# A change to a kernel

A Trainium2 kernel in raw Bass. Each change is traced through the code before it is run; then its result is given, and at the end why.

## The inputs

From the reference program:

~~~python
D_MODEL = 2048
BATCH = 1
SEQ = 512
DEPTH = 1
CHUNK = 64
D_MIX = D_MODEL
N_ATTN_HEADS = 16
HEAD_DIM = 64
D_ATTN = N_ATTN_HEADS * HEAD_DIM
D_RNN = D_MIX - D_ATTN
N_RNN_BLOCKS = 16
RNN_BLOCK = D_RNN // N_RNN_BLOCKS
RNN_CONV_W = 4
RG_C = 8.0
D_FF = 3 * D_MODEL
FFN_CONV_W = 3
Q_BLOCK = 128
EPS = 1e-6
D_IN = 3 * D_ATTN + N_ATTN_HEADS + 2 * D_RNN
SPLITS = (D_ATTN, 2 * D_ATTN, 3 * D_ATTN, 3 * D_ATTN + N_ATTN_HEADS, 3 * D_ATTN + N_ATTN_HEADS + D_RNN)
kernel_name = "fox_rglru_hymba_sandwich_block"
_drawn_inputs = setup_inputs
def setup_inputs(seed: int = 0) -> dict:
    key = jax.random.key(seed)
    ks = jax.random.split(key, 24)
    f32 = jnp.float32
    nrm = lambda k, shape, s: jax.random.normal(k, shape, f32) * s
    gain = lambda k, shape: 1.0 + 0.02 * jax.random.normal(k, shape, f32)
    L = DEPTH
    u = jax.random.uniform(ks[10], (L, D_RNN), f32, 0.9, 0.999)
    a0 = u ** (1.0 / RG_C)
    rg_lambda = jnp.log(a0) - jnp.log1p(-a0)
    return {
        "x": jax.random.normal(ks[0], (BATCH, SEQ, D_MODEL), f32),
        "norm_mix_pre": gain(ks[1], (L, D_MODEL)),
        "w_in": nrm(ks[2], (L, D_MODEL, D_IN), D_MODEL ** -0.5),
        "b_forget": 2.0 + 0.5 * jax.random.normal(ks[3], (L, N_ATTN_HEADS), f32),
        "conv_rnn_w": nrm(ks[4], (L, RNN_CONV_W, D_RNN), RNN_CONV_W ** -0.5),
        "conv_rnn_b": nrm(ks[5], (L, D_RNN), 0.01),
        "w_rg_a": nrm(ks[6], (L, N_RNN_BLOCKS, RNN_BLOCK, RNN_BLOCK), RNN_BLOCK ** -0.5),
        "b_rg_a": nrm(ks[7], (L, D_RNN), 0.01),
        "w_rg_x": nrm(ks[8], (L, N_RNN_BLOCKS, RNN_BLOCK, RNN_BLOCK), RNN_BLOCK ** -0.5),
        "b_rg_x": nrm(ks[9], (L, D_RNN), 0.01),
        "rg_lambda": rg_lambda,
        "norm_attn_out": gain(ks[11], (L, D_ATTN)),
        "norm_rnn_out": gain(ks[12], (L, D_RNN)),
        "w_out": nrm(ks[13], (L, D_MIX, D_MODEL), D_MIX ** -0.5),
        "norm_mix_post": gain(ks[14], (L, D_MODEL)),
        "norm_ffn_pre": gain(ks[15], (L, D_MODEL)),
        "w_gate": nrm(ks[16], (L, D_MODEL, D_FF), D_MODEL ** -0.5),
        "w_up": nrm(ks[17], (L, D_MODEL, D_FF), D_MODEL ** -0.5),
        "conv_ffn_w": nrm(ks[18], (L, FFN_CONV_W, D_FF), FFN_CONV_W ** -0.5),
        "conv_ffn_b": nrm(ks[19], (L, D_FF), 0.01),
        "w_down": nrm(ks[20], (L, D_FF, D_MODEL), D_FF ** -0.5),
        "norm_ffn_post": gain(ks[21], (L, D_MODEL)),
    }
def setup_inputs(seed=0):
    import zlib
    import numpy as np
    out = dict(_drawn_inputs(seed))
    spreads = {}
    factors = {'b_rg_a': 26.838,
     'b_rg_x': 8.0,
     'norm_attn_out': 16.333,
     'norm_rnn_out': 17.232,
     'norm_mix_post': 3.389,
     'norm_ffn_pre': 3.309,
     'conv_ffn_b': 22.862,
     'norm_ffn_post': 16.402}
    for name, (base, spread) in spreads.items():
        noise = np.random.default_rng([zlib.crc32(name.encode()), seed]).standard_normal(out[name].shape)
        drawn = base * np.exp(spread * noise) if base else spread * noise
        out[name] = __import__('jax').numpy.asarray(drawn.astype(out[name].dtype))
    for name, factor in factors.items():
        out[name] = (out[name] * factor).astype(out[name].dtype)
    return out
~~~

## The kernel

This version passes the check below. Parts that the changes do not touch are left out, as marked.

~~~python
from contextlib import ExitStack
import concourse.bass as bass
from concourse import mybir
F32 = mybir.dt.float32
F32R = mybir.dt.float32r
ALU = mybir.AluOpType
ACT = mybir.ActivationFunctionType
AXX = mybir.AxisListType.X
P = 128
S = 512
D = 2048
KT = D // P
# ... lines 13 to 18 left out
QT = S // P
UK = 8
UW = UK * P
# ... lines 22 to 30 left out
NS = FT - PLAIN
# ... lines 32 to 41 left out
ND = CH * PAIRS_OUT
# ... lines 43 to 52 left out
def splits(i, n):
    return N_FAST + 7 * i + n + 1 - sum(1 for j, left in UNSPLIT.items() for m in left if (j, m) <= (i, n))
# ... lines 55 to 84 left out
def word(t):
    return t.bitcast(F32)
# ... lines 87 to 103 left out
def block_kernel(nc, xT, par_d, weights, gate_w, out):
    negc_d = nc.dram_tensor("negc", [2 * NP, S], F32, kind="Internal").ap()
    t_d = nc.dram_tensor("t_spill", [CH, 7, P, CK * HS], F32, kind="Internal").ap()
    s_d = nc.dram_tensor("w_sums", [ND, 2, P, UW], F32, kind="Internal").ap()
    y_d = nc.dram_tensor("y_parts", [KT, P, S], F32, kind="Internal").ap()
    with ExitStack() as ctx:
# ... lines 110 to 118 left out
        cols = sb("cols", [2, QT])
# ... lines 120 to 169 left out
        gw_hi = sb_in(mix, "gw_hi", [2, P], F32R)
        gw_lo = sb_in(mix, "gw_lo", [2, P], F32R)
        stats = sb_in(mix, "stats", [3, QT])
        lam4 = sb_in(mix, "lam4", [NP])
        lam8 = sb_in(mix, "lam8", [NP])
        lt = sb_in(mix, "lt", [6, NP])
        mask = sb_in(mix, "mask", [P])
        acc_b = sb_in(mix, "acc_b", [S])
        mix.close()
        y_low = sm[0:HD, 0:2 * S].rearrange("p (e s) -> p e s", e=2)
        f_raw = ev[:].rearrange("p (k n) -> p k n", n=32)
        f_w = pt_hi[0][:, 0:2 * S].rearrange("p (k a n) -> p k a n", a=2, n=32)
        f_x, f_e, f_s, f_z, f_p = [w1[:, 64 * i:64 * i + 64] for i in range(5)]
        start = ExitStack()
        x_sb = sb_in(start, "x_sb", [KT, S])
        start.close()
        outp = ExitStack()
        sb_in(outp, "y_t_place", [KT, S])
        og = sb_in(outp, "og", [KT, S])
        x1 = sb_in(outp, "x1", [KT, S])
        rms_a = sb_in(outp, "rms_a", [S])
        rms_b = sb_in(outp, "rms_b", [S])
        o1 = sb_in(outp, "o1", [S])
        o2 = sb_in(outp, "o2", [S])
        outp.close()
        spare = ExitStack()
        sb_in(spare, "y_and_og_place", [2 * KT * S - 2 * S + 16])
        w_3 = sb_in(spare, "w_3", [2, UW], F32R)
        spare.close()
        plain = ExitStack()
        tsum_f32 = sb_in(plain, "tsum_f32", [4, 2, UK, HS])
        plain.close()
        ffn = ExitStack()
        tsum = sb_in(ffn, "tsum", [4, 2, UK, HS], F32R)
        raw_s1 = sb_in(ffn, "raw_s1", [2, UW])
        raw_a22 = sb_in(ffn, "raw_a22", [UW])
        pv = sb_in(ffn, "pv", [HS])
        y_rest = sb_in(ffn, "y_rest", [S])
        sb_in(ffn, "rest_of_x1_7", [UW - HS - S])
        raw_s3 = sb_in(ffn, "raw_s3", [UW])
        raw_s24 = sb_in(ffn, "raw_s24", [UW])
        sb_in(ffn, "line_of_2", [LINE // 4])
        w_2 = sb_in(ffn, "w_2", [2, UW], F32R)
        gb = sb_in(ffn, "gb", [S + 2])
        cv = sb_in(ffn, "cv", [S])
        up = sb_in(ffn, "up", [S])
        h_out = sb_in(ffn, "h_out", [2, S])
        p1 = sb_in(ffn, "p1", [HS])
        pu = sb_in(ffn, "pu", [HS])
        ffn.close()
        names = """par_landed hi_done split_done unit_used consts_set zeros_set
            act_hi_done act_split sq_done sq_added sums_cleared sum_done std_done rms_set
            wf_landed wf_hi_done wf_split f_done f_low_done f_taken f_ready f_exp negc_ready negc_stored negc_spread negc_copied
            negc_landed lam_negabs lam_exp lam_ready
            gw_landed gw_hi_done gw_split q_taken q_hi_done q_split k_taken k_hi_done k_split
            v_taken vt_done v_hi_done v_split x_taken xc_done xc_hi_done xc_split g_taken gel_done
            s_taken max_done exp_done probs_ready pt_done pt_hi_done pt_split pv_done ylo_done ya_taken
            gates_done gates_taken gate_funcs yr_done ysq_done ynorm_ready wo_taken o_done osq_done osum_ready
            res_landed og_scaled x1_done x1_stored x1sq_done x1sum_ready
            gate_taken tap_done conv_done gelu_done h_done x1_gained t_formed t_hi_done t_split
            a11_landed a12_landed a22_landed s3_half s3_landed s2_done s4_done
            p1_copied pu_done pw_done c22_done c11_taken c12_done c21_done
# ... lines 232 to 238 stand in the diff
         act_hi_done, act_split, sq_done, sq_added, sums_cleared, sum_done, std_done, rms_set,
         wf_landed, wf_hi_done, wf_split, f_done, f_low_done, f_taken, f_ready, f_exp,
         negc_ready, negc_stored, negc_spread, negc_copied,
         negc_landed, lam_negabs, lam_exp, lam_ready,
         gw_landed, gw_hi_done, gw_split, q_taken, q_hi_done, q_split, k_taken, k_hi_done, k_split,
         v_taken, vt_done, v_hi_done, v_split, x_taken, xc_done, xc_hi_done, xc_split, g_taken, gel_done,
         s_taken, max_done, exp_done, probs_ready, pt_done, pt_hi_done, pt_split, pv_done, ylo_done, ya_taken,
         gates_done, gates_taken, gate_funcs, yr_done, ysq_done, ynorm_ready,
         wo_taken, o_done, osq_done, osum_ready,
         res_landed, og_scaled, x1_done, x1_stored, x1sq_done, x1sum_ready,
         gate_taken, tap_done, conv_done, gelu_done, h_done, x1_gained, t_formed,
         t_hi_done, t_split,
         a11_landed, a12_landed, a22_landed, s3_half, s3_landed, s2_done, s4_done,
         p1_copied, pu_done, pw_done, c22_done, c11_taken, c12_done, c21_done,
# ... lines 253 to 259 stand in the diff
        x_landed = [sem(f"x_landed{c}") for c in range(len(X_CHUNKS))]
        raw_landed = [sem(f"raw_landed{s}") for s in range(2)]
        qk_done = [sem(f"qk_done{e}") for e in range(2)]
        s1_half = [sem(f"s1_half{s}") for s in range(2)]
        s1_landed = [sem(f"s1_landed{s}") for s in range(2)]
        t_landed = [sem(f"t_landed{n}") for n in range(7)]
        y_stored = [sem(f"y_stored{n}") for n in range(2)]
        y_back = [sem(f"y_back{n}") for n in range(2)]
        def wait_s1(eng, i):
            if i < NS:
                eng.wait_ge(s1_landed[i % 2], i // 2 * 16 + 16)
            else:
                eng.wait_ge(s1_half[i % 2], i // 2 * 16 + 16)
        def wait_s3(eng, i):
            if i < NS:
                eng.wait_ge(s3_landed, 16 * i + 16)
            else:
                eng.wait_ge(s3_half, 16 * i + 16)
        def col(name, i=0):
            c = COLS[name] + i
            return par[:, c:c + 1] if isinstance(c, int) else par[:, bass.ds(c, 1)]
        def tile_of(t, i, part=slice(0, P)):
            return t[part, i] if isinstance(i, int) else t[part, bass.ds(i, 1), :].rearrange("p a s -> p (a s)")
        def one_col(t, i):
            return t[:, i:i + 1] if isinstance(i, int) else t[:, bass.ds(i, 1)]
        def flat(t):
            return t[:].rearrange("p a s -> p (a s)")
        def by_head(bank):
            return bank[:].rearrange("p (j e d) -> p j e d", j=QT, e=2)
        def k_tiles(t):
            return t.rearrange("p (a b n) -> p a b n", b=2, n=P)
        def w_slot(q):
            k = (q + 2) % 3
            return (k_tiles(w_2[:, 0]), k_tiles(w_2[:, 1])) if k == 2 else (w_hi[k], w_lo[k])
        w3_hi, w3_lo = k_tiles(w_3[:, 0]), k_tiles(w_3[:, 1])
        def act_quadrant(r, n):
            c = slice(HS * n, HS * n + HS)
            return [a[:, UK * r:UK * r + UK, c] for a in (act_hi, act_lo, act_hi_f32, act_lo_f32)]
        def t_slot(t):
            return tsum[:, t, 0], tsum[:, t, 1], tsum_f32[:, t, 0], tsum_f32[:, t, 1]
        P00, P01, P10, P11 = [act_quadrant(r, n) for r in range(2) for n in range(2)]
        T0, T1, T2, T3 = [t_slot(t) for t in range(4)]
        OPERANDS = ((P00, T0, T1, T2, P10, P11, T3), (P01, P00, T0, T1, T2, P10, P11), (T3, P01, P00, T0, T1, T2, P10),
                    (P11, T3, P01, P00, T0, T1, P10))
        def operand(i, n):
            return OPERANDS[0 if i < NS else 1 + (i - NS) // PAIRS_OUT][n]
        def t_free_after(c, n):
            last = N_FAST + 7 * (NS - 1 + PAIRS_OUT * c)
            if n == 0:
                return last - 7 if c else N_FAST
            return last + 7 if c == CH - 1 and n == 6 else last + n
        t2_flat = tsum_f32[:, 2].rearrange("p a k n -> p (a k n)")
        Y_TILES = [gb[:, 0:S], cv[:], up[:], sq[:, 0]] + [t2_flat[:, S * t:S * t + S] for t in range(8)] + [
            h_out[:, 0], h_out[:, 1], y_rest[:], rms[:]]
        Y_STAGE = ((rms[:], y_rest[:]), (h_out[:, 0], h_out[:, 1]))
        def x1_place(t):
            return (P11, T3)[t // 8][2 + t // 4 % 2][:, t % 4 * 2:t % 4 * 2 + 2]
        def in_two(t):
            return t.rearrange("p (a n) -> p a n", n=HS)
        def down_weights(i, r, kh):
            c, o = (i - NS) // PAIRS_OUT, (i - NS) % PAIRS_OUT
            u, n = U_DOWN + o // 2 * PER_GROUP + CK * c, o % 2 * 2 * P + r * P
            return weights[u:u + CK].rearrange("u p (t n) -> t p u n", t=2)[kh][:, :, n:n + P]
# ... lines 323 to 330 left out
        def _(sp):
# ... lines 332 to 335 left out
            def opening_unit(m):
                c = m * 2 * P
                if m > 1:
                    sp.wait_ge(split_done, m - 1)
# ... lines 340 to 362 left out
            for n, w in enumerate(FIRST_ORDER, OPENING):
                sp.wait_ge(split_done, n - 1)
                sp.dma_start(raw[:, n % 2], weights[U_MIX + w]).then_inc(raw_landed[n % 2], 16)
            with sp.Fori(1, NP) as p:
                for i, w in enumerate(PAIR_ORDER):
                    sp.wait_ge(split_done, p * PER_PAIR + (i - 1))
                    sp.dma_start(raw[:, i % 2], weights[bass.ds(p * PER_PAIR + (U_MIX + w), 1)].rearrange(
                        "a p n -> p (a n)")).then_inc(raw_landed[i % 2], 16)
            for c, parts in enumerate(OUT_PARTS):
                sp.wait_ge(split_done, N_OUT + c - 1)
# ... lines 373 to 377 left out
            def whole_units(t0, t1):
                with sp.Fori(t0, t1) as t:
                    for s in range(2):
                        sp.wait_ge(split_done, t * 2 + (s - 1))
# ... lines 382 to 384 left out
            for m in range(OPEN):
                s, half, c = m % 2, m // 4, m % 4 * 2 * P
                four = weights[U_FF:U_FF + OPEN].rearrange("(i h) p n -> h p i n", h=2)[half][:, :, c:c + 2 * P]
                sp.wait_ge(split_done, N_FF + m - 1)
                sp.dma_start(raw[:, s].rearrange("p (i n) -> p i n", i=4), four).then_inc(raw_landed[s], 16)
            whole_units((N_FF + OPEN) // 2, N_FAST // 2)
            def weights_read(i, n):
                if split_here(i, n):
                    sp.wait_ge(split_done, splits(i, n))
# ... lines 394 to 397 left out
            for i in range(NF):
# ... lines 399 to 407 left out
                else:
                    sp.dma_start(raw_s1[:, i % 2], s_d[i - NS, 0]).then_inc(s1_half[i % 2], 16)
# ... lines 410 to 412 left out
                else:
                    sp.wait_ge(split_done, N_FAST - 1)
# ... lines 415 to 424 left out
                else:
                    sp.dma_start(raw_s3[:], s_d[i - NS, 1]).then_inc(s3_half, 16)
# ... lines 427 to 429 left out
                else:
                    sp.wait_ge(split_done, N_FAST)
# ... lines 432 to 443 left out
            for t in range(KT):
                sp.wait_ge(x1_stored, 16 * KT)
                sp.wait_ge(unit_used, N_FAST + 7 * (NF - 1) + 1 + t // 8)
                sp.dma_start(x1_place(t), in_two(out[:, t])).then_inc(x1_back, 16)
            for t in range(KT):
                if t in ADD_BY_DVE:
                    sp.wait_ge(taken_d, 1 + ADD_BY_DVE.index(t))
                else:
                    sp.wait_ge(taken_p, 1 + [k for k in range(KT) if k not in ADD_BY_DVE].index(t))
# ... lines 453 to 455 left out
        def _(pool):
# ... lines 457 to 479 left out
            def copy_for_sums(n):
                for k in range(2):
                    pool.dma_start(in_k(s_d[n, k]), down_weights(NS + n, 1, 0)).then_inc(s_copied, 16)
            def add_for_sums(n):
                pool.wait_ge(s_copied, 32 * n + 32)
                pool.dma_start(in_k(s_d[n, 0]), down_weights(NS + n, 1, 1), accum_op=ALU.add).then_inc(s_added, 16)
                pool.dma_start(in_k(s_d[n, 1]), down_weights(NS + n, 0, 0), accum_op=ALU.add).then_inc(s_added, 16)
# ... lines 487 to 505 left out
            def store_pair(m):
                pool.wait_ge(h_done, 2 * m + 2)
                c, k = m // CK, slice(m % CK * HS, m % CK * HS + HS)
                pool.dma_start(t_d[c, 2:4, :, k].rearrange("a p n -> p a n"), in_two(h_out[:, 1])).then_inc(to_stored, 16)
                pool.wait_ge(te_ready, m + 1)
                pool.dma_start(t_d[c, 0:2, :, k].rearrange("a p n -> p a n"), in_two(h_out[:, 0])).then_inc(te_stored, 16)
# ... lines 512 to 514 left out
                pool.dma_start(t_d[c, 5, :, k], qb).then_inc(tq_stored, 16)
            def store_t3(m):
                pool.wait_ge(t3_ready, m + 1)
                c, k = m // CK, slice(m % CK * HS, m % CK * HS + HS)
                pool.dma_start(t_d[c, 6, :, k], h_out[:, 1, 0:HS]).then_inc(t3_stored, 16)
            def store_after(j):
                if j % 2:
                    store_pair(j // 2)
                elif j:
                    store_t3(j // 2 - 1)
            def load_t(c, n):
                pool.wait_ge(unit_used, t_free_after(c, n))
                m = CK * (c + 1)
                for stored_t, each in ((to_stored, 16), (te_stored, 16), (tq_stored, 32), (t3_stored, 16)):
                    pool.wait_ge(stored_t, each * m)
                pool.dma_start(operand(NS + PAIRS_OUT * c, n)[3], t_d[c, T_PLACE[n]].rearrange("p (k n) -> p k n", n=HS)).then_inc(t_landed[n], 16)
            def store_y(i):
                n = i - NS
                for done in (c11_taken, c12_done, c22_done, c21_done):
                    pool.wait_ge(done, i + 1)
                if n == PAIRS_OUT:
                    for e in range(2):
                        pool.wait_ge(y_stored[e], 16 * PAIRS_OUT)
                for half in range(2):
                    t = n % PAIRS_OUT * 2 + half
                    if n < PAIRS_OUT:
                        pool.dma_start(y_d[t], Y_STAGE[n % 2][half]).then_inc(y_stored[n % 2], 16)
                    else:
                        pool.dma_start(y_d[t], Y_STAGE[n % 2][half], accum_op=ALU.add).then_inc(y_stored[n % 2], 16)
            def load_y(t):
                pool.dma_start(Y_TILES[t], y_d[t]).then_inc(y_back[t // 2 % 2 if t < 4 else 0], 16)
            def load_first_y():
                pool.wait_ge(h_done, FT)
                pool.wait_ge(tq_stored, 32 * HT)
                pool.wait_ge(y_stored[0], 16 * PAIRS_OUT + 64)
                pool.wait_ge(y_stored[1], 16 * PAIRS_OUT + 32)
                for t in range(4):
                    load_y(t)
            def load_other_y():
                pool.wait_ge(unit_used, N_FAST + 7 * (NS + 2 * PAIRS_OUT - 1) + 6)
                pool.wait_ge(pu_done, NS + 2 * PAIRS_OUT + 1)
                for e in range(2):
                    pool.wait_ge(y_stored[e], 32 * PAIRS_OUT)
                for t in range(4, KT):
                    load_y(t)
            def add_to_s1(i):
                pool.wait_ge(s1_half[i % 2], i // 2 * 16 + 16)
                pool.dma_start(raw_s1[:, i % 2], weights[U_FF + 4 * (PLAIN + i) + 3], accum_op=ALU.add).then_inc(
                    s1_landed[i % 2], 16)
            def add_to_s3(i):
                pool.wait_ge(s3_half, 16 * i + 16)
                pool.dma_start(raw_s3[:], weights[U_FF + 4 * (PLAIN + i)], accum_op=ALU.add).then_inc(s3_landed, 16)
            for j in range(PLAIN - 2):
                store_after(j)
            add_to_s1(0)
            add_to_s3(0)
            store_after(PLAIN - 2)
            add_to_s1(1)
            for i in range(NF):
                c, o = (i + 1 - NS) // PAIRS_OUT, (i + 1 - NS) % PAIRS_OUT
                if i == NS + PAIRS_OUT + 4:
                    load_first_y()
                if i > NS and i - 1 < NS + 2 * PAIRS_OUT:
# ... lines 578 to 583 stand in the diff
                    for n in range(1, 3):
                        load_t(c, n)
                    if i == NS - 1:
                        store_after(PLAIN - 1 + i)
                    for n in range(3, 7):
                        load_t(c, n)
                elif i <= NS:
                    store_after(PLAIN - 1 + i)
                elif i == NS + 1:
                    store_t3(HT - 1)
                if i + 1 < NS:
                    add_to_s3(i + 1)
                if i + 2 < NS:
                    add_to_s1(i + 2)
                if i == NS + 2 * PAIRS_OUT:
                    load_other_y()
            adds = [t for t in range(KT) if t not in ADD_BY_DVE]
            pool.wait_ge(x1_back, 16 * KT)
            for t in adds:
                pool.wait_ge(z_done, t + 1)
                pool.tensor_tensor(x1_place(t), x1_place(t), in_two(Y_TILES[t]), ALU.add).then_inc(taken_p, 1)
        @block.scalar
        def _(act):
            def split(u, s, more=MORE):
                act.wait_ge(raw_landed[s], (u - s) * 8 + (16 + more[s]))
                at_least(act, unit_used, u - 1)
                act.activation(w_hi[s], k_tiles(raw[:, s]), ACT.Copy).then_inc(hi_done, 1)
            def root(n, bank, dst, width=D):
                act.wait_ge(sum_done, n)
                act.activation(dst, bank[:], ACT.Sqrt, scale=1.0 / width, bias=eps[:, 0:1]).then_inc(std_done, 1)
            def column_roots(n, sums):
                act.wait_ge(sum_done, n)
                act.activation(cols[:, 0], sums[:, 0:QT], ACT.Sqrt, scale=1.0 / D, bias=eps[:, 0:1]).then_inc(
                    std_done, 1)
            def pt_his(n, e):
                for b, (c, w) in enumerate(T_BANKS):
                    act.wait_ge(pt_done, n * 3 + (b + 1))
                    act.activation(pt_hi[e][:, c:c + w], HEAD_BANKS[e][b][:, 0:w], ACT.Copy).then_inc(pt_hi_done, 1)
            def exps(n, i0, i1):
                for i, (qt, _, _, c) in list(enumerate(S_SEGS))[i0:i1]:
                    act.wait_ge(max_done, n * 4 + (i + 1))
                    seg = sm[:, c:c + P * (qt + 1)]
                    act.activation(seg, seg, ACT.Exp, bias=stats[:, 0, i:i + 1],
                                   accum_out=stats[:, 1, i:i + 1]).then_inc(exp_done, 1)
            def gates(p, a, b):
                act.wait_ge(gates_done, p)
                act.activation(rg[:], a[:], ACT.Sigmoid, bias=col("b_a", p - 1)).then_inc(gates_taken, 1)
                act.activation(ig[:], b[:], ACT.Sigmoid, bias=col("b_x", p - 1)).then_inc(gates_taken, 1)
            def gate_exponentials(p):
                act.wait_ge(gates_taken, p * 2)
                act.activation(tt[:], rg[:], ACT.Tanh, scale=one_col(lam4, p - 1)).then_inc(gate_funcs, 1)
                act.activation(ae[:], rg[:], ACT.Exp, scale=one_col(lam8, p - 1)).then_inc(gate_funcs, 1)
            def gate_root(p):
                act.wait_ge(gate_funcs, p * 3 - 1)
                act.activation(st[:], tt[:], ACT.Sqrt).then_inc(gate_funcs, 1)
            def gelu(p):
                act.wait_ge(g_taken, p)
                act.activation(gel[:], ev[:], ACT.Gelu_apprx_tanh).then_inc(gel_done, 1)
            def gate_weights(p):
                act.wait_ge(gw_landed, p * 16 + 16)
                act.activation(gw_hi[:], gw[:], ACT.Copy).then_inc(gw_hi_done, 1)
            def high_of(dst, src, taken, p, done):
                act.wait_ge(taken, p + 1)
                act.activation(dst[:], src[:], ACT.Copy).then_inc(done, 1)
            def v_his(p):
                act.wait_ge(vt_done, p)
                act.activation(v_hi, by_head(PJ[1]), ACT.Copy).then_inc(v_hi_done, 1)
            def attention_low(p, a, b):
                for e, bank in enumerate((a, b)):
                    act.wait_ge(pv_done, p * 2 - 1 + e)
                    act.activation(y_low[:, e], bank[HD:], ACT.Copy).then_inc(ylo_done, 1)
# ... lines 655 to 716 left out
            def x_his(k0, k1):
                for c, (a, b) in enumerate(X_CHUNKS):
                    if k0 <= a < k1:
                        act.wait_ge(x_landed[c], 16)
                        for k in range(a, b):
                            act.activation(act_hi[:, k], x_sb[:, k], ACT.Copy, scale=col("g_pre", k)).then_inc(
# ... lines 723 to 729 left out
            act.activation(w_hi[0][:, :, 0], k_tiles(raw[:, 0])[:, :, 0], ACT.Copy).then_inc(first_hi_done, 1)
            x_his(1, 2)
            act.wait_ge(raw_landed[0], 32)
            act.activation(w_hi[0][:, :, 1], k_tiles(raw[:, 0])[:, :, 1], ACT.Copy).then_inc(hi_done, 1)
# ... lines 734 to 747 left out
            act.activation(f_w[:, :, 0], f_raw, ACT.Copy).then_inc(wf_hi_done, 1)
# ... lines 749 to 754 left out
            act.activation(w2[0:2 * NP], PJ[0][32:32 + 2 * NP], ACT.Copy).then_inc(f_low_done, 1)
# ... lines 756 to 765 left out
            for e, bank in enumerate((PT[0], PT[2])):
                act.activation(negc[:, e], bank[:], ACT.Copy).then_inc(negc_copied, 1)
# ... lines 768 to 777 left out
            def y_hi(k):
                act.activation(act_hi[:, k], y_t[:, k], ACT.Copy, scale=col("g_y", k)).then_inc(act_hi_done, 1)
# ... lines 780 to 798 left out
            act.activation(w3_hi, k_tiles(raw[:, 1]), ACT.Copy).then_inc(hi_done, 1)
# ... lines 800 to 805 left out
            act.activation(w_hi[0], k_tiles(raw[:, 0]), ACT.Copy).then_inc(hi_done, 1)
# ... lines 807 to 829 left out
            def x1_tile(k):
                if k:
                    act.wait_ge(x1_done, k + 2)
                    act.activation(act_hi[:, k], x1[:, k], ACT.Copy, scale=col("g_ffn", k)).then_inc(act_hi_done, 1)
                else:
                    act.wait_ge(x1_done, 1)
                    act.activation(act_hi[:, 0, 0:HS], x1[:, 0, 0:HS], ACT.Copy, scale=col("g_ffn", 0)).then_inc(
                        x1_hi_h0, 1)
                    act.wait_ge(x1_done, 2)
                    act.activation(act_hi[:, 0, HS:S], x1[:, 0, HS:S], ACT.Copy, scale=col("g_ffn", 0)).then_inc(
# ... lines 840 to 851 left out
            def gain_x1(k):
                act.wait_ge(act_split, AFTER_Y + k + KT // 2 + 1)
                for n in (k, k + KT // 2):
                    ins = act.activation(x1[:, n], x1[:, n], ACT.Copy, scale=col("g_ffn", n))
                ins.then_inc(x1_gained, 1)
            def t_hi(k):
                act.wait_ge(t_formed, k + 1)
                act.activation(tsum[:, :, 0, k], sq[:].rearrange("p a (b n) -> p (a b) n", n=HS), ACT.Copy).then_inc(
                    t_hi_done, 1)
            def last_tap(j):
                at_least(act, h_done, j)
                act.wait_ge(gate_taken, j + 1)
                act.activation(cv[:], gb[:, 2:2 + S], ACT.Identity, scale=col("ffn_w", j + 2 * FT),
                               bias=col("ffn_b", j)).then_inc(tap_done, 1)
            split(N_FF + 9, 1)
            act.wait_ge(x1_stored, 16 * KT)
            gain_x1(0)
            gain_x1(1)
            split(N_FF + 10, 0)
            gain_x1(2)
            gain_x1(3)
            split(N_FF + 11, 1)
            root(5, SB[2], std)
            gain_x1(4)
            split(N_FF + 12, 0)
            last_tap(0)
            gain_x1(5)
            split(N_FF + 13, 1)
            gelu_gate(0)
            last_tap(1)
            split(N_FF + 14, 0)
            gelu_gate(1)
            t_hi(0)
            last_tap(2)
            split(N_FF + 15, 1)
            gelu_gate(2)
            gain_x1(6)
            last_tap(3)
            split(N_FF + 16, 0)
            t_hi(1)
            gelu_gate(3)
            gain_x1(7)
            split(N_FF + 17, 1)
            t_hi(2)
            split(N_FF + 18, 0)
            t_hi(3)
            split(N_FF + 19, 1)
            last_tap(4)
            t_hi(4)
            split(N_FF + 20, 0)
            t_hi(5)
            gelu_gate(4)
            split(N_FF + 21, 1)
            t_hi(6)
            split(N_FF + 22, 0)
            t_hi(7)
            split(N_FF + 23, 1)
            def product_hi(i, n):
                q = 7 * i + n
                if not split_here(i, n):
                    return
                if n == 0:
                    act.wait_ge(a11_landed, 16 * i + 16)
                elif n == 1:
                    act.wait_ge(s2_done, i + 1)
                elif n == 2:
                    wait_s1(act, i)
                elif n == 3:
                    wait_s3(act, i)
                elif n == 4:
                    act.wait_ge(a12_landed, 16 * i + 16)
                elif n == 5:
                    act.wait_ge(s4_done, i + 1)
                else:
                    act.wait_ge(a22_landed, 16 * i + 16)
                act.wait_ge(unit_used, N_FAST + q - 2)
# ... lines 928 to 933 stand in the diff
                act.activation(hi, summed, ACT.Copy).then_inc(th_done, 1)
            def t_n_after(i, n, convert):
                for c in range(CH):
                    for m, turn in T_TURNS[c]:
                        if 7 * (i - (NS - 1 + PAIRS_OUT * c)) + n == turn:
                            convert(c, m)
            def hi(i, n):
                if i < NF:
                    product_hi(i, n)
                    t_n_after(i, n, t_n_hi)
            def y_square(k, done):
                act.wait_ge(done, NS + 2 * PAIRS_OUT + k // 2 + 1)
                at_least(act, yacc_added, k)
                act.activation(sq[:, 1], Y_TILES[k], ACT.Square).then_inc(ysq2_done, 1)
            hi(0, 0)
            last_tap(PLAIN - 1)
            hi(0, 1)
            for i in range(NF):
                j = PLAIN + i
                hi(i, 2)
                y_pair = 2 * (i - 1 - NS - 2 * PAIRS_OUT)
                if y_pair >= 0:
                    y_square(y_pair, c12_done)
                if 0 < i <= NS:
                    last_tap(j - 1)
                hi(i, 3)
                act.wait_ge(unit_used, N_FAST + 7 * i + 1)
                if i:
                    act.wait_ge(c21_done, i)
                else:
                    act.wait_ge(tq_stored, 64)
                act.activation(p1[:], banks[2 + 3 * (i % 2)][:, 0:HS], ACT.Copy).then_inc(p1_copied, 1)
                hi(i, 4)
                if i <= NS:
                    gelu_gate(j - 1)
                if y_pair >= 0:
                    y_square(y_pair + 1, c21_done)
                hi(i, 5)
                hi(i, 6)
                if NS <= i < NS + 2 * PAIRS_OUT:
                    n = i - NS
                    act.wait_ge(unit_used, N_FAST + 7 * i + 5)
                    if n == 0:
                        act.wait_ge(gate_taken, FT)
                    elif n == 1:
                        act.wait_ge(te_stored, 16 * HT)
                        act.wait_ge(t3_stored, 16 * HT)
                    else:
                        act.wait_ge(y_stored[n % 2], 32 * (n // 2))
                    act.activation(Y_STAGE[n % 2][0][:, 0:HS], banks[2 + 3 * (i % 2)][:, 0:HS], ACT.Copy).then_inc(
                        c11_taken, 1)
                hi(i + 1, 0)
                hi(i + 1, 1)
            act.activation(cols[:, 0, 0:1], eps[:, 0:1], ACT.Sqrt)
            ya, yb = Y_TILES[KT - 2], Y_TILES[KT - 1]
            act.wait_ge(yacc_added, KT - 2)
            for done, src, dst in ((c22_done, yb[:, HS:], pu[:]), (c11_taken, ya[:, 0:HS], sq[:, 1, 0:HS]),
                                   (c12_done, ya[:, HS:], sq[:, 1, HS:S]), (c21_done, yb[:, 0:HS], pv[:])):
                act.wait_ge(done, NF)
                act.activation(dst, src, ACT.Square).then_inc(ysq2_done, 1)
            act.wait_ge(sum_done, 6)
            act.activation(cols[:, 0], banks[0][:, 0:QT], ACT.Sqrt, scale=1.0 / D).then_inc(root_done, 1)
        @block.vector
        def _(dve):
            chain = Chain(dve, dve_chain)
            def split(u, s):
                dve.wait_ge(hi_done, u + 1)
                dve.tensor_tensor(w_lo[s], k_tiles(raw[:, s]), word(w_hi[s]), ALU.subtract).then_inc(split_done, 1)
            def lo_of_scaled(k, src, gain, n):
                dve.wait_ge(act_hi_done, n + 1)
                dve.scalar_tensor_tensor(out=tile_of(act_lo, k), in0=tile_of(src, k), scalar=col(gain, k),
                                         in1=word(tile_of(act_hi, k)), op0=ALU.mult,
# ... lines 1006 to 1010 left out
            def invert_columns():
                dve.wait_ge(std_done, 4)
                chain(dve.reciprocal(cols[:, 1], cols[:, 0]))
                shape = [P, QT // 2, P]
                for n in range(2):
                    dve.tensor_tensor(sq[:, 0, HS * n:HS * n + HS].rearrange("p (a b) -> p a b", a=QT // 2),
                                      ident[:].unsqueeze(1).broadcast_to(shape),
                                      cols[:, 1, QT // 2 * n:QT // 2 * n + QT // 2].unsqueeze(2).broadcast_to(shape),
# ... lines 1019 to 1063 left out
            def pt_los(n, e):
                for b, (c, w) in enumerate(T_BANKS):
                    dve.wait_ge(pt_hi_done, n * 3 + (b + 1))
                    dve.tensor_tensor(pt_lo[e][:, c:c + w], HEAD_BANKS[e][b][:, 0:w], word(pt_hi[e][:, c:c + w]),
# ... lines 1068 to 1101 left out
            def v_los(p):
                dve.wait_ge(v_hi_done, p)
                dve.tensor_tensor(v_lo, by_head(PJ[1]), word(v_hi), ALU.subtract).then_inc(v_split, 1)
# ... lines 1105 to 1151 left out
            def low_of(dst, src, hi, hi_sem, p, done):
                dve.wait_ge(hi_sem, p + 1)
                dve.tensor_tensor(dst[:], src[:], word(hi[:]), ALU.subtract).then_inc(done, 1)
# ... lines 1155 to 1238 left out
            dve.tensor_tensor(w_lo[0][:, :, 0], k_tiles(raw[:, 0])[:, :, 0], word(w_hi[0][:, :, 0]),
                              ALU.subtract).then_inc(first_split, 1)
            x_los(1, 2)
            dve.wait_ge(hi_done, 1)
            dve.tensor_tensor(w_lo[0][:, :, 1], k_tiles(raw[:, 0])[:, :, 1], word(w_hi[0][:, :, 1]),
                              ALU.subtract).then_inc(split_done, 1)
# ... lines 1245 to 1263 left out
            dve.tensor_tensor(f_w[:, :, 1], f_raw, word(f_w[:, :, 0]), ALU.subtract).then_inc(wf_split, 1)
# ... lines 1265 to 1296 left out
            def y_lo(k):
                dve.wait_ge(act_hi_done, KT + Y_ORDER.index(k) + 1)
                dve.scalar_tensor_tensor(out=act_lo[:, k], in0=y_t[:, k], scalar=col("g_y", k), in1=word(act_hi[:, k]),
# ... lines 1300 to 1321 left out
            dve.wait_ge(hi_done, N_OUT + 6)
            dve.tensor_tensor(w3_lo, k_tiles(raw[:, 1]), word(w3_hi), ALU.subtract).then_inc(split_done, 1)
# ... lines 1324 to 1397 left out
            def x1_lo_half(n):
                c = slice(HS * n, HS * n + HS)
                return dve.scalar_tensor_tensor(out=act_lo[:, 0, c], in0=x1[:, 0, c], scalar=col("g_ffn", 0),
                                                in1=word(act_hi[:, 0, c]), op0=ALU.mult, op1=ALU.subtract)
# ... lines 1402 to 1442 left out
            def t_of_pair(m):
                e, o = h_out[:, 0], h_out[:, 1]
# ... lines 1445 to 1453 left out
            def t3_of_pair(m):
                dve.wait_ge(to_stored, 16 * m + 16)
                dve.wait_ge(tq_ready, m + 1)
                o = h_out[:, 1]
# ... lines 1458 to 1464 left out
            def up_tile(j, bank, used):
# ... lines 1466 to 1468 left out
                dve.tensor_tensor(h_out[:, j % 2], bank[:], cv[:], ALU.mult).then_inc(h_done, 1)
# ... lines 1470 to 1490 left out
                chain(dve.scalar_tensor_tensor(out=t_f32[:, 0], in0=b22, scalar=-1.0, in1=t_f32[:, 1], op0=ALU.mult,
                                               op1=ALU.subtract))
                dve.scalar_tensor_tensor(out=t_f32[:, 3], in0=t_f32[:, 0], scalar=-1.0, in1=b21, op0=ALU.mult,
                                         op1=ALU.subtract).then_inc(t_formed, 1)
            def t_lo(k):
                dve.wait_ge(t_hi_done, k + 1)
                dve.tensor_tensor(tsum[:, :, 1, k], t_f32, word(tsum[:, :, 0, k]), ALU.subtract).then_inc(t_split, 1)
            def open_used(j, part):
                return N_FF + (OPEN if j < 2 else 4 * j + 2 + 2 * part)
            split(N_FF + 11, 1)
            invert_root(5, rms[:], std, 4)
            dve.scalar_tensor_tensor(out=acc[:], in0=std, scalar=EPS * D / P, in1=std, op0=ALU.mult, op1=ALU.mult)
            chain(dve.memset(gb[:, 0:2], 0.0))
            split(N_FF + 12, 0)
            gate_in(0, SB[0], open_used(0, 0))
            taps(0)
            split(N_FF + 13, 1)
            up_tile(0, SB[1], open_used(0, 1))
            t_after(0)
            gate_in(1, PT[0], open_used(1, 0))
            t_form(0)
            taps(1)
            split(N_FF + 14, 0)
            up_tile(1, PT[1], open_used(1, 1))
            t_after(1)
            gate_in(2, PJ[0], open_used(2, 0))
            t_lo(0)
            taps(2)
            split(N_FF + 15, 1)
            up_tile(2, PJ[1], open_used(2, 1))
            t_after(2)
            gate_in(3, PT[2], open_used(3, 0))
            t_form(1)
            taps(3)
            split(N_FF + 16, 0)
            t_lo(1)
            t_form(2)
            split(N_FF + 17, 1)
            up_tile(3, SB[2], open_used(3, 1))
            t_after(3)
            t_lo(2)
            t_form(3)
            split(N_FF + 18, 0)
            t_lo(3)
            t_form(4)
            split(N_FF + 19, 1)
            gate_in(4, PJ[0], open_used(4, 0))
            t_lo(4)
            t_form(5)
            taps(4)
            split(N_FF + 20, 0)
            t_lo(5)
            t_form(6)
            split(N_FF + 21, 1)
            up_tile(4, PJ[1], open_used(4, 1))
            t_after(4)
            t_lo(6)
            t_form(7)
            split(N_FF + 22, 0)
            t_lo(7)
            split(N_FF + 23, 1)
            def product_lo(i, n):
                q = 7 * i + n
# ... lines 1554 to 1559 stand in the diff
                return [b[:, 0:HS] for b in banks[2 + 3 * (i % 2):5 + 3 * (i % 2)]]
            def form_s2(i):
                wait_s1(dve, i)
                dve.wait_ge(a11_landed, 16 * i + 16)
                dve.tensor_tensor(raw_s24[:], raw_s1[:, i % 2], raw[:, 0], ALU.add).then_inc(s2_done, 1)
            def form_s4(i):
                dve.wait_ge(a12_landed, 16 * i + 16)
                dve.wait_ge(s2_done, i + 1)
                dve.tensor_tensor(raw_s24[:], raw_s24[:], raw[:, 1], ALU.add).then_inc(s4_done, 1)
            def fast_h(j, i):
                dve.wait_ge(gelu_done, j + 1)
                dve.wait_ge(c21_done, i + 1)
                h_slot_free(j)
                dve.scalar_tensor_tensor(out=h_out[:, j % 2], in0=up[:], scalar=-1.0, in1=cv[:], op0=ALU.mult,
                                         op1=ALU.mult).then_inc(h_done, 1)
            def t_n_lo(c, n):
                dve.wait_ge(th_done, t_splits(c, n))
                for i in range(NS + PAIRS_OUT * c, NS + PAIRS_OUT * c + 2):
                    if not split_here(i, n):
                        dve.wait_ge(unit_used, N_FAST + 7 * i + n + 1)
                hi, lo, _, summed = operand(NS + PAIRS_OUT * c, n)
                dve.tensor_tensor(lo, summed, word(hi), ALU.subtract).then_inc(tn_split, 1)
            def t_n_after(i, n, convert):
                for c in range(CH):
                    for m, turn in T_TURNS[c]:
                        if 7 * (i - (NS - 1 + PAIRS_OUT * c)) + n == turn:
                            convert(c, m)
            def lo(i, n):
                if i < NF:
                    product_lo(i, n)
                    t_n_after(i, n, t_n_lo)
            def y_pair(i):
                o = i - NS - 2 * PAIRS_OUT
                return Y_TILES[2 * o], Y_TILES[2 * o + 1]
            def c21_of(i):
                dve.wait_ge(unit_used, N_FAST + 7 * i + 7)
                b = regions(i)[1]
                if i < NS:
                    ins = dve.tensor_tensor(up[:, 0:HS], b, p1[:], ALU.add)
                elif i < NS + 2 * PAIRS_OUT:
                    ins = dve.scalar_tensor_tensor(out=Y_STAGE[(i - NS) % 2][1][:, 0:HS], in0=b, scalar=-1.0, in1=p1[:],
                                                   op0=ALU.mult, op1=ALU.subtract)
                else:
                    y = y_pair(i)[1][:, 0:HS]
                    ins = dve.tensor_tensor(y, y, b, ALU.subtract)
                ins.then_inc(c21_done, 1)
            def first_of_b(i):
                b = regions(i)[1]
                dve.wait_ge(p1_copied, i + 1)
                if i < NS + 2 * PAIRS_OUT:
                    if i == 0:
                        dve.wait_ge(tq_stored, 64)
                    dve.wait_ge(unit_used, N_FAST + 7 * i + 2)
                    dve.tensor_tensor(pu[:], b, p1[:], ALU.add).then_inc(pu_done, 1)
                    return
                ya, yb = y_pair(i)
                o = i - NS - 2 * PAIRS_OUT
                dve.wait_ge(y_back[o if o < 2 else 0], 32 if o < 2 else 32 + 16 * (KT - 4))
                chain(dve.tensor_tensor(ya[:, HS:], ya[:, HS:], p1[:], ALU.add))
                chain(dve.tensor_tensor(in_two(yb), in_two(yb), p1[:].unsqueeze(1).broadcast_to([P, 2, HS]), ALU.subtract))
                dve.wait_ge(unit_used, N_FAST + 7 * i + 2)
                dve.tensor_tensor(ya[:, HS:], ya[:, HS:], b, ALU.add).then_inc(pu_done, 1)
            def c22_of(i):
# ... lines 1623 to 1714 left out
            chain(dve.reciprocal(cols[:, 1], cols[:, 0]))
            diag, shape = raw_s24[:, 0:S], [P, QT // 2, P]
            for n in range(2):
                dve.tensor_tensor(diag[:, HS * n:HS * n + HS].rearrange("p (a b) -> p a b", a=QT // 2),
                                  ident[:].unsqueeze(1).broadcast_to(shape),
                                  cols[:, 1, QT // 2 * n:QT // 2 * n + QT // 2].unsqueeze(2).broadcast_to(shape),
                                  ALU.mult).then_inc(diag_done, 1)
            dve.wait_ge(x1_back, 16 * KT)
            dve.wait_ge(spread_done, 5)
            for t in range(KT):
                y = Y_TILES[t]
                dve.scalar_tensor_tensor(out=y, in0=y, scalar=col("g_ffn_post", t), in1=banks[1][:], op0=ALU.mult,
                                         op1=ALU.mult).then_inc(z_done, 1)
                if t in ADD_BY_DVE:
                    dve.wait_ge(z_done, t + 1)
                    dve.tensor_tensor(x1_place(t), x1_place(t), in_two(y), ALU.add).then_inc(taken_d, 1)
        @block.tensor
        def _(pe):
# ... lines 1733 to 1746 left out
            def unit(u, s, half, bank, start, stop, each=None, middle=None):
                pe.wait_ge(split_done, u + 1)
# ... lines 1749 to 1756 left out
            def unit_by_tokens(u, s, half, bank, start, stop, middle=None):
                pe.wait_ge(split_done, u + 1)
# ... lines 1759 to 1863 left out
            def opening_unit(m):
                for kt in range(2):
# ... lines 1866 to 1868 left out
                    elif m == 0 or kt == 0:
                        pe.wait_ge(split_done, m + 1)
# ... lines 1871 to 1942 left out
            for c in range(3):
                pe.wait_ge(split_done, N_OUT + c + 1)
# ... lines 1945 to 1953 left out
            pe.wait_ge(split_done, N_OUT + 4)
# ... lines 1955 to 1957 left out
            pe.wait_ge(split_done, N_OUT + 5)
# ... lines 1959 to 1961 left out
            pe.wait_ge(split_done, N_OUT + 6)
# ... lines 1963 to 1983 left out
            pe.wait_ge(split_done, N_FF)
# ... lines 1985 to 2009 left out
            for m in range(OPEN):
                pe.wait_ge(split_done, N_FF + m + 1)
# ... lines 2012 to 2041 left out
            def fast_product(i, n, region, start):
                hi, lo = w_slot(7 * i + n)
                t_hi, t_lo = operand(i, n)[0:2]
                pe.wait_ge(split_done, splits(i, n))
# ... lines 2046 to 2160 left out
~~~

## The check

Each version is built for the chip and then run in the instruction-level simulator with its race detector on. The run must end, and the outputs must be finite and agree with the reference within bounds. A version can fail by a data race, a semaphore race, a deadlock, NaN or inf, wrong values, a read of memory that it has not written, or a refusal by the build. The simulator fills memory that was never written with NaN and refuses most reads of bytes that still belong to an earlier tile. The race detector takes semaphore waits and drains, with what follows from them, as order. Queue order serves between TensorE's matmuls and transposes, except in the row-tile case below; on another engine it does not order a compute instruction's write after an earlier compute instruction's read, whatever the distance. It also counts as data races, when nothing orders them, two engines on one PSUM bank and 32-partition quadrant, reads included; two matmuls from different row tiles of one tiling mode into one bank and quadrant; and two Pool instructions in which different Q7 cores both read or both write the same 16 partitions, the cores being counted from each operand's start partition. A wait on an engine's compute instruction covers its earlier compute instructions. Most reads of SBUF or PSUM bytes last written under another tensor's name are refused, padding included.

## Change 1, to the kernel above

~~~diff
--- before.py
+++ after.py
@@ -232,7 +232,7 @@
             diag_done spread_done
             s_copied s_added te_ready tq_ready t3_ready te_stored to_stored tq_stored t3_stored
             th_done tn_split ysq2_done yacc_added root_done
-            z_done x1_back taken_d taken_p
+            z_done x1_back taken_d taken_p neg_done lo_landed
             last_h0_made x1_hi_h0 x1_split_h0
             stored dve_chain""".split()
         (par_landed, hi_done, split_done, unit_used, consts_set, zeros_set,
@@ -253,7 +253,7 @@
          diag_done, spread_done,
          s_copied, s_added, te_ready, tq_ready, t3_ready, te_stored, to_stored, tq_stored, t3_stored,
          th_done, tn_split, ysq2_done, yacc_added, root_done,
-         z_done, x1_back, taken_d, taken_p,
+         z_done, x1_back, taken_d, taken_p, neg_done, lo_landed,
          last_h0_made, x1_hi_h0, x1_split_h0,
          stored, dve_chain) = [sem(n) for n in names]
         first_landed, first_hi_done, first_split = [sem(n) for n in ("first_landed", "first_hi_done", "first_split")]
@@ -578,6 +578,9 @@
                     store_y(i - 1)
                 if i == NS - 6:
                     load_t(0, 0)
+                if i == NS + 3:
+                    pool.wait_ge(neg_done, 1)
+                    pool.dma_start(w_2[:, 1], s_d[4, 0].bitcast(F32R), accum_op=ALU.add).then_inc(lo_landed, 16)
                 if i >= NS and c + 1 < CH and o == PAIRS_OUT - 1:
                     load_t(c + 1, 0)
                 if i >= NS - 1 and c < CH and o == 0:
@@ -928,6 +931,9 @@
                 if q == 0:
                     act.wait_ge(t_formed, 8)
                 act.activation(w_slot(q)[0], k_tiles(RAW_OF[n](i)), ACT.Copy).then_inc(hi_done, 1)
+                if (i, n) == (NS + 4, 2):
+                    act.wait_ge(hi_done, splits(i, n))
+                    act.activation(w_slot(q)[1], word(w_slot(q)[0]), ACT.Copy, scale=-1.0).then_inc(neg_done, 1)
             def t_n_hi(c, n):
                 act.wait_ge(t_landed[n], 16 * c + 16)
                 hi, _, _, summed = operand(NS + PAIRS_OUT * c, n)
@@ -1554,6 +1560,10 @@
                 if not split_here(i, n):
                     return
                 hi, lo = w_slot(q)
+                if (i, n) == (NS + 4, 2):
+                    dve.wait_ge(lo_landed, 16)
+                    dve.memset(cols[:, 1, 0:1], 0.0).then_inc(split_done, 1)
+                    return
                 dve.wait_ge(hi_done, splits(i, n))
                 dve.tensor_tensor(lo, k_tiles(RAW_OF[n](i)), word(hi), ALU.subtract).then_inc(split_done, 1)
             def regions(i):
~~~

### Trace

1. The diff, hunk by hunk.
 - Hunks 1 and 2 add two semaphores, `neg_done` and `lo_landed`, to the name string and to the unpacking tuple.
 - Hunk 3, Pool loop at `i == NS + 3`: wait for `neg_done` 1, then an accumulating DMA from `s_d[4, 0].bitcast(F32R)` into `w_2[:, 1]`, which adds 16 to `lo_landed`.
 - Hunk 4, ScalarE `product_hi` at `(NS + 4, 2)`: wait on `hi_done`, then write `-word(w_slot(q)[0])` into `w_slot(q)[1]`, incrementing `neg_done`.
 - Hunk 5, VectorE `product_lo` at `(NS + 4, 2)`: wait for `lo_landed` 16, memset `cols[:, 1, 0:1]`, increment `split_done`, return.

2. Hunks 1 and 2. Both lists gain the names at the same place, after `taken_p`, in the same order, so no later name shifts. Each has one producer. The space sum does not change, since no buffer is added.

3. Numbers. `D_FF = 6144` gives FT = 48. Plain tiles take four units each. The last plain split is `split(N_FF + 23, 1)`, and `last_tap` is called for 0..4 and then for `PLAIN - 1`, so PLAIN = 6, NS = 42 and N_FAST = N_FF + 24. `PAIRS_OUT` must be 8 (KT = 16, two tiles each); `OPERANDS` has three rows after the first, so CH = 3, ND = 24 and NF = 66. The changed product is (46, 2), q = 7*46 + 2 = 324.

4. Does `w_slot(324)` name `w_2`? `k = (q + 2) % 3` = 326 % 3 = 2, so it returns `k_tiles(w_2[:, 0]), k_tiles(w_2[:, 1])`. The DMA destination `w_2[:, 1]` is exactly the low half. Had k been 0 or 1 the DMA would have hit another product's weights; it does not.

5. Is `s_d[4, 0]` the same weight data? For n = 2 ScalarE waits with `wait_s1`, and SP fills `raw_s1[:, i % 2]` from `s_d[i - NS, 0]`; 46 - 42 = 4. The table `RAW_OF` is left out, but the wait and `form_s2` fix n = 2 on `raw_s1`. `k_tiles` only regroups the 1024 columns and is applied to source and destination alike, so flat column c of `w_2[:, 1]` corresponds to flat column c of `s_d[4, 0]`. The result is raw - hi, as `product_lo` formed.

6. Is `s_d[4, 0]` final when Pool's DMA reads it? The chain is `neg_done` <- ScalarE <- `s1_half[0]` at 46 // 2 * 16 + 16 = 384 <- SP's load of the same bytes. SP's own wait for the accumulate is in left-out lines, but SP reads those bytes first and the new read follows that load's completion. Entry 4 is written only by `copy_for_sums(4)` and `add_for_sums(4)`, and a third writer is not printed. Two reads of the same DRAM bytes do not conflict.

7. ScalarE, the free slot. Before the high write stands `act.wait_ge(unit_used, N_FAST + q - 2)` = N_FAST + 322, which means products 0..321 are used. The previous tenant of `w_2` is q = 321, product (45, 6). Its matmuls have read both halves, and TensorE had waited for its `split_done`, which covers VectorE's earlier write of the low half. The new write to `w_2[:, 1]` is therefore ordered after both. If (45, 6) was unsplit, the tenant is older and the bound still holds.

8. ScalarE, read after write. The new ACTIVATE reads the high part just written by the preceding one. It waits `hi_done >= splits(46, 2)`. Is that count the one reached after this product's increment? The old `product_lo` waited for the same expression before reading the same high half, so the count includes it. ScalarE is waiting on an instruction already ahead of it in its queue, so no cycle. Input is fp32 by `word`, output F32R in SBUF, scale an immediate: legal. Minus a rounded number remains representable.

9. The DMA's operands. Accumulation is tied to the software path (the Trainium skill, DMA page: accumulate and cast are SWDGE only), and Pool issues it. The page also says a float32r source is read as float32 and a float32r destination always casts; that again requires Pool, which is met. Whether the builder takes accumulate together with that cast is not stated. If the source were rounded before the add, the low half would be zero for this one product. If rounding follows or is absent, the value is raw - hi to F32R or fp32. Both are finite; the first would cost one product its low part, a loss that, by a guess not checked here, `split_here` being false already suggests is tolerated. This remains a risk, not a finding.

10. The accumulate reads its destination. The same page warns that nothing may touch those bytes in between. The writer before it is the negation, awaited by `neg_done` 1. The next access is TensorE's, gated by `split_done`. The bytes were last written as `w_2`, so the name is right and nothing is unwritten.

11. Pool's position: can the wait close a cycle? At `i == 45` Pool first runs `store_y(44)`, then waits. ScalarE must reach `hi(46, 2)`, at the top of its iteration 46. In iteration 45, n = 3, it needs `y_stored[1] >= 32`, given by `store_y(43)`, issued by Pool at i = 44. In iteration 44, n = 2, it needs `y_stored[0] >= 32` from `store_y(42)`. Both precede the new wait. Product (45, 6) needs T operands of chunk 0, loaded at Pool iterations 36 and 41. The next `load_t` comes at o = 7, i = 48. The defs and loop of Pool that are printed contain no sums call after i = 45, so loads of `s_d` do not hang on it. No cycle here.

12. VectorE's side of the same question. Pool needs `c11_taken`, `c12_done`, `c22_done` and `c21_done` >= 45 before it issues the new DMA, and VectorE now blocks at `lo(46, 2)` until it lands. ScalarE in iteration 45 waits `c21_done` >= 45 before `hi(45, 4)`, and the old `lo(46, 2)` needed a later high part, so `c21_of(44)` must stand before it in VectorE's queue. The places of `c22` and `c12` of 44 are in left-out lines. Of the products of 44, `c21_of` waits for the last, `unit_used` + 7, so the others are ready no later. Iterations before it hold no reason to put them behind `lo(46, 2)`. Afterwards `store_y(45)` is merely delayed; ScalarE needs it at iteration 47 (n = 5, `y_stored[1] >= 64`), after Pool has moved on.

13. Does the special case actually run? Both branches sit after `if not split_here(i, n): return`. `UNSPLIT` is left out. Were (46, 2) unsplit, `neg_done` would never rise. `t_n_lo` names only products 42 and 43 of chunk 0 as places where unsplit products matter for the T parts, and 46 is not among them. That is suggestive only.

14. VectorE's memset. `cols[:, 1, 0:1]` was read by `invert_columns` on VectorE, and queue order does not order this write after that read. But intermediate `split_done` increments on VectorE cover that read; TensorE waits for them, raises `unit_used`, ScalarE waits for that, and `lo_landed` follows from ScalarE's `neg_done`. So the memset is ordered. The later `chain(dve.reciprocal(cols[:, 1], cols[:, 0]))` overwrites the column before diag reads it. It follows roots formed from TensorE's sums, after TensorE waited for this `split_done`. ScalarE's `cols[:, 0, 0:1]` is another column.

15. TensorE. `pe.wait_ge(split_done, splits(i, n))` is met by the memset's single increment, so the total is unchanged. The memset starts only after `lo_landed` 16, which is the DMA's full count, and that follows `neg_done`, hence the high write too. Both halves are visible. SP's reuse of `raw_s1[:, 0]` for i = 48 waits through `weights_read` on `split_done`, which by the same chain covers ScalarE's read; VectorE no longer reads it for the low part.

16. Semaphore values: `neg_done` goes 0 to 1, waited once. `lo_landed` goes 0 to 16, waited once, with one DMA. No shared increment can satisfy either wait wrongly.

17. Weighing. No fault is established. The riskiest new access is the accumulate into `w_2[:, 1]`, closed by `pool.wait_ge(neg_done, 1)` before it and `dve.wait_ge(lo_landed, 16)` after it. What remains is the builder's view of accumulation into float32r, then the unseen `UNSPLIT` and the unseen VectorE order. The forecast is that the version should pass.

Verdict before the run: it passes the check (chance of passing: 72 in 100).

### Result

The version passed the check.

## Why change 1 passed

A near version failed with a data race:

~~~text
RaceCondition: Single-core race (core 0)
WRITE(h_out) without proper synchronization with prior op READ(h_out) that updates y_stored1 to 48, but this WRITE only waited on y_stored1 >= 32. The prior op is SDMA packets on SWDGE queue 0 (qPoolDynamic) engines 0,1,2,3,4,5,6,7,8,9,10,11,12,13,14,15 (#346 on engine 0).
Prior Instruction I-1817 :  PL DMACopy wait:S[c21_done]>=46 out=[dt.float32@y_parts_set+393216:[[512, 128], [1, 512]]] in=[dt.float32@h_out_set:[[1024, 128], [1, 512]]] queue=qPoolDynamic mode=Copy oob_is_err=True cce_op=AluOpType.bypass single_packet=False ant_dge_precooked=False  update:S[y_stored1]+=16
[cut]
~~~

From that version to this one:

~~~diff
--- before.py
+++ after.py
@@ -1563,5 +1563,5 @@
                 if (i, n) == (NS + 4, 2):
                     dve.wait_ge(lo_landed, 16)
-                    dve.memset(h_out[:, 0, 0:1], 0.0).then_inc(split_done, 1)
+                    dve.memset(cols[:, 1, 0:1], 0.0).then_inc(split_done, 1)
                     return
                 dve.wait_ge(hi_done, splits(i, n))
~~~

The easiest place to break was the stand-in VectorE write that carries the `split_done` increment. It starts after `dve.wait_ge(lo_landed, 16)`, which covers the accumulate issued at Pool's `i == NS + 3` (45), but not Pool's next trip.

At i = 46, Pool issues `store_y(45)`. There n = 3, so `Y_STAGE[1]` sends `h_out[:, 0]` to `y_d[6]`. The near run names that DMA: offset 393216 = 6 * 128 * 512, `c21_done` >= 46, and `y_stored1` raised to 48. The near memset of `h_out[:, 0, 0:1]` was known to follow only `y_stored1` >= 32, which is `store_y(43)`. By the message, that is a write unordered with a read.

The passing version writes `cols[:, 1, 0:1]`. The earlier reader, `invert_columns`, precedes later `split_done` increments on VectorE. TensorE waits for those and raises `unit_used`, ScalarE waits for that before `neg_done`, and `lo_landed` follows. The later `dve.reciprocal(cols[:, 1], cols[:, 0])` rewrites the column before the diagonal uses it.

In `w_2[:, 1]`, `unit_used` >= N_FAST + 322 frees the slot. `pool.wait_ge(neg_done, 1)` orders the accumulate after the negation, and the full 16 orders TensorE after the accumulate. By the DMA skill page, only the full 16 means that all the data has landed.

On a chip. No chip run of this version is shown, and a pass in the simulator leaves that open.

The trace in hindsight. The forecast was right. Step 14 decided it, by ordering the `cols` write after its old reader; steps 7, 10 and 15 close the accumulate. Recounted: q = 324, slot 2, `s_d[4, 0]`, `s1_half` 384, `y_stored[1]` 32 and 64 all hold.

Step 9 left open whether the build takes an accumulate into float32r; it does, and the values stay within bounds. Its remark that `split_here` being false "already suggests is tolerated" was a guess, and wrong: an unsplit product takes its weights whole, as float32, and drops no low part. Step 13 rested on the left-out `UNSPLIT`; the pass shows (46, 2) is split, since `neg_done` would otherwise stay 0 and Pool would hang. Step 12 rested on VectorE lines left out; the pass shows no cycle.

To carry over. When a dummy write is added only to carry a semaphore increment, check its target against every reader still to be issued on other queues, here the staging stores that follow the awaited DMA on Pool.
